# A change to a kernel

A Trainium2 kernel in raw Bass. Each change is traced through the code before it is run; then its result is given, and at the end why.

## The inputs

From the reference program:

~~~python
D_MODEL = 1024
BATCH = 1
SEQ = 256
DEPTH = 1
DEC_BATCH = 8
DEC_SEQ = 16
PAST_LEN = 128
CHUNK = 64
D_POOL = D_MODEL // 2
N_POOL_GROUPS = 4
POOL_GROUP = D_POOL // N_POOL_GROUPS
POOL_WINDOWS = (2, 4, 8, 16)
POOL_HIST = 15
N_HEADS = 8
HEAD_DIM = 64
D_ATTN = N_HEADS * HEAD_DIM
N_IDX_HEADS = 4
IDX_DIM = 64
IDX_SCALE = (IDX_DIM ** -0.5) * (N_IDX_HEADS ** -0.5)
ATTN_SCALE = HEAD_DIM ** -0.5
TOPK_MAX = 256
Q_BLOCK = 32
NUM_BUCKETS = 32
MAX_DISTANCE = 128
N_EXPERTS = 32
TOP_K = 4
D_FF = D_MODEL
SWIGLU_LIMIT = 7.0
SWIGLU_ALPHA = 1.702
MOE_BLOCK = 256
EPS = 1e-6
COL_SIZES = (D_POOL, D_ATTN, D_ATTN, D_ATTN, N_IDX_HEADS * IDX_DIM, IDX_DIM, N_IDX_HEADS, D_MODEL, D_MODEL)
D_IN = D_POOL + 3 * D_ATTN + N_IDX_HEADS * IDX_DIM + IDX_DIM + N_IDX_HEADS + 2 * D_MODEL
kernel_name = 'hybrid_pool_dsa_moe_streaming_step'
_drawn_inputs = setup_inputs
def setup_inputs(seed: int = 0) -> dict:
    key = jax.random.key(seed)
    ks = jax.random.split(key, 24)
    f32 = jnp.float32
    nrm = lambda k, shape, scale=1.0: jax.random.normal(k, shape, f32) * scale
    gain = lambda k, shape: 1.0 + 0.05 * jax.random.normal(k, shape, f32)
    return {
        'x_prompt': nrm(ks[0], (BATCH, SEQ, D_MODEL)),
        'x_sample': nrm(ks[1], (DEC_BATCH, DEC_SEQ, D_MODEL)),
        'cache_k': nrm(ks[2], (DEPTH, DEC_BATCH, PAST_LEN, N_HEADS, HEAD_DIM)),
        'cache_v': nrm(ks[3], (DEPTH, DEC_BATCH, PAST_LEN, N_HEADS, HEAD_DIM)),
        'cache_idx_k': nrm(ks[4], (DEPTH, DEC_BATCH, PAST_LEN, IDX_DIM)),
        'state_pool': nrm(ks[5], (DEPTH, DEC_BATCH, POOL_HIST, D_POOL)),
        'rel_bias': nrm(ks[6], (NUM_BUCKETS, N_HEADS), 0.2),
        'norm1_g': gain(ks[7], (DEPTH, D_MODEL)),
        'w_in': nrm(ks[8], (DEPTH, D_MODEL, D_IN), D_MODEL ** -0.5),
        'q_norm_g': gain(ks[9], (DEPTH, HEAD_DIM)),
        'k_norm_g': gain(ks[10], (DEPTH, HEAD_DIM)),
        'w_pool': nrm(ks[11], (DEPTH, N_POOL_GROUPS, POOL_GROUP, POOL_GROUP), POOL_GROUP ** -0.5),
        'pool_scale': gain(ks[12], (DEPTH, D_POOL)),
        'w_branch_pool': nrm(ks[13], (DEPTH, D_POOL, D_MODEL), D_POOL ** -0.5),
        'w_branch_attn': nrm(ks[14], (DEPTH, D_ATTN, D_MODEL), D_ATTN ** -0.5),
        'w_out': nrm(ks[15], (DEPTH, D_MODEL, D_MODEL), D_MODEL ** -0.5),
        'norm2_g': gain(ks[16], (DEPTH, D_MODEL)),
        'w_router': nrm(ks[17], (DEPTH, D_MODEL, N_EXPERTS), D_MODEL ** -0.5),
        'b_router': nrm(ks[18], (DEPTH, N_EXPERTS), 0.01),
        'w_gate_up': nrm(ks[19], (DEPTH, N_EXPERTS, D_MODEL, 2 * D_FF), D_MODEL ** -0.5),
        'b_gate_up': nrm(ks[20], (DEPTH, N_EXPERTS, 2 * D_FF), 0.02),
        'w_down': nrm(ks[21], (DEPTH, N_EXPERTS, D_FF, D_MODEL), D_FF ** -0.5),
        'b_down': nrm(ks[22], (DEPTH, N_EXPERTS, D_MODEL), 0.02),
    }
def setup_inputs(seed=0):
    import zlib
    import numpy as np
    out = dict(_drawn_inputs(seed))
    spreads = {}
    factors = {'b_gate_up': 5.496, 'b_down': 6.326}
    for name, (base, spread) in spreads.items():
        noise = np.random.default_rng([zlib.crc32(name.encode()), seed]).standard_normal(out[name].shape)
        drawn = base * np.exp(spread * noise) if base else spread * noise
        out[name] = __import__('jax').numpy.asarray(drawn.astype(out[name].dtype))
    for name, factor in factors.items():
        out[name] = (out[name] * factor).astype(out[name].dtype)
    return out
~~~

## The kernel

This version passes the check below. Parts that the changes do not touch are left out, as marked.

~~~python
from contextlib import ExitStack
import concourse.bass as bass
import numpy as np
from concourse import mybir
F32 = mybir.dt.float32
F32R = mybir.dt.float32r
I32 = mybir.dt.int32
ALU = mybir.AluOpType
ACT = mybir.ActivationFunctionType
AX = mybir.AxisListType
P = 128
D = 1024
KC = D // P
SEQ, DEC_B, DEC_S, PAST = 256, 8, 16, 128
NT = (SEQ + DEC_B * DEC_S) // P
TOK = NT * P
H, HD = 8, 64
# ... lines 18 to 23 left out
E, TOPK, FF = 32, 4, 1024
LIMIT, ALPHA = 7.0, 1.702
EPS = 1e-6
# ... lines 27 to 36 left out
SLOTS = 64
# ... lines 38 to 42 left out
PAIRS_E = E // 2
MAXPASS = TOK // SLOTS
BLOCKS = (4, 1, 2, 3, 0, 5, 6, 8, 7)
# ... lines 46 to 49 left out
STREAM = [(b, j, a) for b in range(2) for j in range(6) for a in range(2)]
GU_STEPS = 4
LAST_BANKS = (6, 7, 0, 1, 2, 3)
LAST_SPLIT = (18, 19, 20, 21, 22, 23)
# ... lines 54 to 85 left out
def flip_constants():
    group = np.kron(np.eye(H), np.eye(DEC_S)[::-1])
# ... lines 88 to 91 left out
def build(nc, I, O):
    keep = ExitStack()
    with keep:
        def sem(name):
            return keep.enter_context(nc.semaphore(name))
# ... lines 97 to 127 left out
        score = at("score", 81, [P, NT, 256])
# ... lines 129 to 166 left out
        sq2 = at("sq2", 88, [P, D])
# ... lines 168 to 178 left out
        aT = at("aT", 128, [P, KC, 2 * SLOTS])
# ... lines 180 to 182 left out
        back = at("back", 139, [P, NT, P])
# ... lines 184 to 187 left out
        eps = small[:, 0:1]
# ... lines 189 to 195 left out
        ssx2, rsx2 = small[:, 96:99], small[:, 99:102]
        MX, SM = (77, 102, 77), (85, 110, 85)
        bank = [keep.enter_context(nc.psum_tensor(f"bank{i}", [P, 512], F32)) for i in range(8)]
# ... lines 199 to 202 left out
        def bc(t, off, dims, parts=P, p0=0):
            row = int(np.prod(t.shape[1:]))
            return bass.AP(t, off + p0 * row, [[row, parts]] + [list(d) for d in dims])
        x_in = [sem(f"x_in{t}") for t in range(NT)]
        cst_in, vec_in, idx_in, bias_in, wpool_in = (sem(s) for s in ("cst_in", "vec_in", "idx_in", "bias_in", "wpool_in"))
        gates_sig, bias_set = sem("gates_sig"), sem("bias_set")
# ... lines 209 to 215 stand in the diff
        pe_small, small_out = sem("pe_small"), sem("small_out")
        qk_sums, qk_rms, qk_ready = sem("qk_sums"), sem("qk_rms"), sem("qk_ready")
        qim_ready, scores_done, relu_done, neg_ready = (sem(s) for s in ("qim_ready", "scores_done", "relu_done", "neg_ready"))
        score_ready = sem("score_ready")
        qk_turned, qkt_ready_a, qkt_ready_v = sem("qk_turned"), sem("qkt_ready_a"), sem("qkt_ready_v")
        bias_neg, logits_done, max_ready, exp_done, probs_ready = (sem(s) for s in ("bias_neg", "logits_done", "max_ready", "exp_done", "probs_ready"))
# ... lines 222 to 236 stand in the diff
        out_sem = sem("out_sem")
        out_sem_a = sem("out_sem_a")
        kout = sem("kout")
# ... lines 240 to 246 stand in the diff
        pick_ready, pickg_ready, gathered, xt_ready = (
            sem(q) for q in ("pick_ready", "pickg_ready", "gathered", "xt_ready"))
        gu_done, gu_copied_a, gu_copied_v, gu_turned, g_ready, sig_ready, gated, a_ready = (
            sem(q) for q in ("gu_done", "gu_copied_a", "gu_copied_v", "gu_turned", "g_ready", "sig_ready", "gated", "a_ready"))
        back_turned, back_ready, down_done, rows_ready, y_part, y_added = (
            sem(q) for q in ("back_turned", "back_ready", "down_done", "rows_ready", "y_part", "y_added"))
        table_set, echain = sem("table_set"), sem("echain")
        V, A, T, G = nc.vector, nc.scalar, nc.tensor, nc.gpsimd
# ... lines 255 to 262 left out
        def last_of(k, part):
            return 4 * ((k - 18) // 2) + 2 * part + k % 2
        def slot_of(k, first):
            q = place(k, first)
            if q in (4, 6, 7):
                r = (4, 6, 7).index(q)
                return ring[:, 2 * r:2 * r + 2, :].rearrange("p a n -> p (a n)")
            if q == DEPTH:
                return opener[:, :]
            return near[:, {5: 4, DEPTH + 1: 5}.get(q, q), :]
# ... lines 273 to 281 left out
        def _(sp):
# ... lines 283 to 287 left out
            def fill(u, src, cols):
                if u >= RING:
                    sp.wait_ge(*freed[u - RING])
                sp.dma_start(ring[:, u % RING, 0:cols].rearrange("p (c n) -> p c n", c=src.shape[1]),
                             src).then_inc(unit_in[u % RING], 16)
            def fill_z(k, halves=(0, 1)):
                win = I["w_in"][0].rearrange("(p c) n -> p c n", c=KC)
                c0, w = block_cols(BLOCKS[k])
                for half in halves:
                    fill(UNIT_OF[k] + half, win[:, 4 * half:4 * half + 4, c0:c0 + w], 4 * w)
            def fill_cache(u, name):
                src = I[name][0].rearrange("b s h d -> s b (h d)")
                for half in range(2):
                    fill(u + half, src[:, 4 * half:4 * half + 4, :], UCOL)
            def fill_branch(u, name):
                src = I[name][0].rearrange("(c p) n -> p c n", p=P)
                for half in range(2):
                    fill(u + half, src[:, 2 * half:2 * half + 2, :], UCOL)
            def load_x(t):
                src = I["x_prompt"][0, t * P:(t + 1) * P, :] if t < 2 else I["x_sample"].rearrange("b s d -> (b s) d")
                sp.dma_start(x[:, t, :], src).then_inc(x_in[t], 16)
# ... lines 309 to 315 left out
            sp.wait_ge(z_out, NT * 4)
            sp.wait_ge(qk_ready, NT)
            sp.dma_start(O[2][0, 0].rearrange("(t p) h d -> p t (h d)", p=P), zqk[:, 0:2, 512:]).then_inc(kout, 16)
            sp.dma_start(O[6][0].rearrange("b s h d -> (b s) (h d)"), zqk[:, 2, 512:]).then_inc(kout, 16)
            sp.dma_start(O[4][0, 0].rearrange("(t p) d -> p t d", p=P), zi[:, 0:2, 256:320]).then_inc(out_sem_a, 16)
            sp.dma_start(O[8][0].rearrange("b s d -> (b s) d"), zi[:, 2, 256:320]).then_inc(out_sem_a, 16)
            sp.dma_start(O[3][0, 0].rearrange("(t p) h d -> p t (h d)", p=P), zv[:, 0:2, :]).then_inc(out_sem_a, 16)
            sp.dma_start(O[7][0].rearrange("b s h d -> (b s) (h d)"), zv[:, 2, :]).then_inc(out_sem_a, 16)
            fill_cache(KC_U, "cache_k")
            fill_z(6)
            sp.wait_ge(z_out, NT * 5)
            sp.dma_start(O[5][0, 0], zu[P - HIST:P, 1, :]).then_inc(kout, 16)
            for b in range(DEC_B):
                sp.dma_start(O[9][0, b], zu[DEC_S * b + 1:DEC_S * (b + 1), 2, :]).then_inc(kout, 16)
# ... lines 330 to 334 left out
            src = I["w_out"][0].rearrange("(p c) n -> p c n", c=KC)
            for q in range(4):
                n, h = divmod(q, 2)
                fill(WO_U + q, src[:, 4 * h:4 * h + 4, 512 * n:512 * n + 512], UCOL)
            gu_t, dn_t = I["w_gate_up"].tensor, I["w_down"].tensor
            def source(k, group, part=0, size=SCOL):
                b, j, a = STREAM[k]
                if j < GU_STEPS:
                    return bass.AP(gu_t, group * (4 * D * 2 * FF) + ((2 * b + a) * (D * 2 * FF) + 2 * j * 2 * FF + part * size),
                                   [[KC * 2 * FF, P], [1, size]])
                return bass.AP(dn_t, group * (4 * FF * D) + ((2 * b + a) * (FF * D) + (j - GU_STEPS) * (FF // 2) * D + part * size),
                               [[4 * D, P], [1, size]])
# ... lines 347 to 352 stand in the diff
            sp.wait_ge(out_sem_a, 64)
            for k in (0, 1, 2, 3):
                load(k, 0, True)
            sp.wait_ge(ba_done, 2 * NT)
            load(5, 0, True)
            sp.wait_ge(mixt_turned, 2 * NT)
            load(6, 0, True)
            sp.wait_ge(res_done, NT)
            load(7, 0, True)
# ... lines 362 to 368 stand in the diff
            sp.wait_ge(bgu_turned, 1)
            load(4, 0, True)
            for part in range(2):
                if part == 0:
                    sp.wait_ge(row_used, 1)
                else:
                    sp.wait_ge(unit_used, 2)
                for k in (PREFETCH, PREFETCH + 1):
                    load_part(k, 0, True, part, slot_in[place(k, True)])
            for k in range(PREFETCH + 2, LOADS):
                before = HOMES.index(k - PREFETCH) if k < PREFETCH + DEPTH else k - DEPTH
                sp.wait_ge(unit_used, before + 1)
                load(k, 0, True)
            sp.wait_ge(route_ready, 1)
            turns = turns_of(sp)
            with sp.Fori(0, turns) as i:
                for k in range(LOADS):
                    sp.wait_ge(unit_used, i * LOADS + (LOADS + k - DEPTH + 1))
                    load(k, (i + 1) % (PAIRS_E // 2), False)
            for k in range(LOADS):
                if k in LAST_SPLIT and k % 2 == 0:
                    continue
                sp.wait_ge(unit_used, turns * LOADS + (LOADS + k - DEPTH + 1))
# ... lines 392 to 400 stand in the diff
                dst = O[0][0, t * P:(t + 1) * P, cols] if t < 2 else O[1].rearrange("b s d -> (b s) d")[:, cols]
                sp.wait_ge(x_done, q + 1)
                sp.dma_start(dst, x[:, t, cols]).then_inc(out_sem, 16)
            sp.wait_ge(out_sem, 16 * 2 * NT)
        @block.gpsimd
        def _(pool):
            G.memset(qim[:], 0.0).then_inc(zeros_set, 1)
# ... lines 408 to 414 left out
            for n, name in enumerate(("q_norm_g", "k_norm_g")):
                pool.dma_start(qkg[:, n, :], bass.AP(I[name].tensor, 0, [[0, P], [1, HD]])).then_inc(vec_in, 16)
            pool.dma_start(wr[:], I["w_router"][0].rearrange("(p c) e -> p c e", c=KC)).then_inc(wr_in, 16)
            pool.dma_start(brow[:], bass.AP(I["b_router"].tensor, 0, [[0, P], [1, E]])).then_inc(wr_in, 16)
# ... lines 419 to 424 left out
            pool.dma_start(biasP[:], bass.AP(scratch, P - 1, [[NREL - 1, P], [P * NREL, H], [1, 256]])).then_inc(bias_in, 16)
            for h in range(H):
                pool.dma_start(bS0[16 * h:16 * h + 16, :],
                               bass.AP(scratch, h * P * NREL + P - 1, [[NREL - 1, DEC_S], [1, PAST + DEC_S]])).then_inc(bias_in, 16)
# ... lines 429 to 437 left out
            G.memset(qblk[:], 0.0).then_inc(zeros_set, 1)
            pool.wait_ge(qk_ready, NT)
            G.memset(ext[:, :, 0:HIST], 0.0).then_inc(zeros_set, 1)
# ... lines 441 to 444 left out
            for h in range(H):
                pool.dma_start(logits[0][DEC_S * h:DEC_S * (h + 1), :, :],
                               bass.AP(neg_rows, 0, [[2 * P, DEC_S], [DEC_S * 2 * P, DEC_B], [1, 2 * P]])).then_inc(neg_in, 16)
# ... lines 448 to 451 left out
            pool.wait_ge(zeros_set, 3)
# ... lines 453 to 463 left out
        def _(act):
            act.dma_start(cst[:], I["c_keep"]).then_inc(cst_in, 16)
            act.dma_start(g1[:], I["norm1_g"][0].rearrange("(p c) -> p c", c=KC)).then_inc(cst_in, 16)
            def square_sum(t):
                act.wait_ge(x_in[t], 16)
                if t:
                    act.wait_ge(sumsq_done, t)
                A.activation(square[:], x[:, t, :], ACT.Square, accum_out=ssx[:, t:t + 1]).then_inc(sumsq_done, 1)
            act.wait_ge(cst_in, 32)
            for t in range(NT):
                act.wait_ge(ht_turned, 2 * t + 2)
                for c in range(4):
                    last = A.activation(hT[:, 4 + c, t * P:(t + 1) * P], bank[HT_BANKS[t] + 1][:, c * P:(c + 1) * P],
                                        ACT.Copy, scale=g1[:, 4 + c:5 + c])
# ... lines 478 to 484 stand in the diff
                n = BLOCKS[k]
                c0, w = block_cols(n)
                act.wait_ge(z_done, NT * k + t + 1)
                src = z_bank(k, t)
                rs = rsx[:, t:t + 1]
                if n == 0:
                    last = A.activation(zu[:, t, :], src[:, 0:w], ACT.Copy, scale=rs)
                elif n in (1, 2):
                    last = A.activation(zqk[:, t, 512 * (n - 1):512 * n], src[:, 0:w], ACT.Copy, scale=rs)
                elif n == 3:
                    last = A.activation(zv[:, t, :], src[:, 0:w], ACT.Copy, scale=rs)
                elif n == 4:
                    A.activation(zi[:, t, :], src[:, 0:GATE0 - ZI0], ACT.Copy, scale=rs)
                    last = A.activation(sg[:, t, 0:c0 + w - GATE0], src[:, GATE0 - c0:w], ACT.Copy, scale=rs)
                else:
                    last = A.activation(sg[:, t, c0 - GATE0:c0 + w - GATE0], src[:, 0:w],
                                        ACT.Copy if n in (5, 6) else ACT.Sigmoid, scale=rs)
                last.then_inc(z_out, 1)
            def cache_keys_out(part):
                act.wait_ge(pe_small, part + 1)
                A.activation(ikcT[:, 4 * part:4 * part + 4, :], bank[7 - part][:, :].rearrange("p (b s) -> p b s", b=4),
                             ACT.Copy).then_inc(small_out, 1)
# ... lines 507 to 521 left out
            A.activation(bvec[:], bank[7][0:H, 0:NREL], ACT.Copy).then_inc(small_out, 1)
            act.wait_ge(pe_small, 4)
            A.activation(qiT[:, :, 0:2 * P].rearrange("p c (t q) -> p t c q", t=2),
                         bank[6][:, :].rearrange("p (t c q) -> p t c q", t=2, c=2), ACT.Copy).then_inc(small_out, 1)
            act.wait_ge(pe_small, 5)
            A.activation(qiT[:, :, 2 * P:], bank[7][:, 0:2 * P].rearrange("p (c q) -> p c q", c=2), ACT.Copy)
            A.activation(ikT[:, 0:2 * P], bank[7][:, 2 * P:], ACT.Copy).then_inc(small_out, 1)
            z_evict(1, 1)
            act.wait_ge(pe_small, 6)
            A.activation(ikT[:, 2 * P:], bank[6][:, 0:P], ACT.Copy).then_inc(small_out, 1)
# ... lines 532 to 540 left out
            A.activation(biasS[:, P:].rearrange("p (b i) -> p b i", b=DEC_B),
                         bc(bS0, P, [(0, DEC_B), (1, DEC_S)]), ACT.Copy).then_inc(bias_set, 1)
            act.wait_ge(qk_sums, NT)
            A.activation(ssqk, ssqk, ACT.Sqrt, bias=eps, scale=1.0 / HD).then_inc(qk_rms, 1)
# ... lines 545 to 550 left out
            def softmax_exp(t):
# ... lines 552 to 554 left out
                for h in range(8):
                    last = A.activation(l[:, h, 0:nk], l[:, h, 0:nk], ACT.Exp, bias=small[:, MX[t] + h:MX[t] + h + 1],
                                        accum_out=small[:, SM[t] + h:SM[t] + h + 1])
                last.then_inc(exp_done, 1)
            def probs_out(dst, m, b, count):
                act.wait_ge(p_turned, count)
                A.activation(dst[:, 4 * m:4 * m + 4, :], bank[b][:, :].rearrange("p (c q) -> p c q", c=4),
                             ACT.Copy).then_inc(p_out_a, 1)
# ... lines 563 to 574 left out
            for g in range(NG):
                act.wait_ge(u_turned, g + 1)
                b = bank[2 + g]
                A.activation(ext[:, g, HIST:HIST + SEQ], b[:, 0:SEQ], ACT.Copy).then_inc(ext_ready, 1)
                seg = ext[:, g, HIST + SEQ:].rearrange("p (b r) -> p b r", b=DEC_B)
                A.activation(seg[:, :, HIST:], b[:, SEQ:TOK].rearrange("p (b i) -> p b i", b=DEC_B), ACT.Copy).then_inc(ext_ready, 1)
                A.activation(seg[:, :, 0:HIST], b[:, TOK:TOK + DEC_B * HIST].rearrange("p (b r) -> p b r", b=DEC_B), ACT.Copy).then_inc(ext_ready, 1)
            def cache_turned_out(r):
                for m in range(4):
                    act.wait_ge(ks_turned, 4 * r + m + 1)
                    if r and m == 0:
                        act.wait_ge(logits_done, 3)
                    A.activation(kTs[:, m, :, :], bank[2 + m][:, :].rearrange("p (c s) -> p c s", c=4),
                                 ACT.Copy).then_inc(ks_out, 1)
# ... lines 589 to 605 left out
            for g in range(NG):
                act.wait_ge(pool_done, g + 1)
                A.activation(poolT[:, g, :], bank[2 + g][:, 0:TOK], ACT.Copy, scale=pscale[:, g:g + 1]).then_inc(pool_ready, 1)
# ... lines 609 to 613 left out
            act.dma_start(g2row[:], bass.AP(I["norm2_g"].tensor, 0, [[0, P], [1, D]])).then_inc(g2_in, 16)
            for t in range(NT):
                act.dma_start(y[E * t:E * t + E, :], I["b_down"][0]).then_inc(bdn_in, 16)
            def mixed_out(t):
                for hf in range(2):
                    act.wait_ge(mixt_turned, 2 * t + hf + 1)
                    A.activation(mixT[:, 4 * hf:4 * hf + 4, t * P:(t + 1) * P],
# ... lines 621 to 629 stand in the diff
                             ACT.Copy).then_inc(x1t_a, 1)
            mixed_out(0)
# ... lines 632 to 635 left out
            x1_out(0)
            second_sum(1)
# ... lines 638 to 644 stand in the diff
            A.activation(table, eps, ACT.Exp)
            def choice_exp(t):
                act.wait_ge(top_ready, 1 + t // 2)
                A.activation(rt[:, 1, t * E:(t + 1) * E], rt[:, 0, t * E:(t + 1) * E], ACT.Exp,
                             bias=small[:, 68 + t:69 + t]).then_inc(rexp_done, 1)
            def gathered_out(n, half):
                act.wait_ge(gathered, 2 * n + (half + 1))
                A.activation(xT[:, 4 * half:4 * half + 4, :], bank[6 + half][:, :].rearrange("p (c s) -> p c s", c=4),
                             ACT.Copy).then_inc(xt_ready, 1)
# ... lines 654 to 656 left out
            A.activation(bguT[:, :, :].rearrange("p e c -> p c e"),
                         bank[5][:, :].rearrange("p (c e) -> p c e", c=16), ACT.Copy).then_inc(bgu_out, 1)
            for half in range(2):
                act.wait_ge(gathered_early, half + 1)
                A.activation(xT[:, 4 * half:4 * half + 4, :], bank[6 + half][:, :].rearrange("p (c s) -> p c s", c=4),
                             ACT.Copy).then_inc(xt_early, 1)
            choice_exp(2)
            act.wait_ge(gt_turned, 1)
            A.activation(back[0:NT * E, 0, :], bank[4][0:NT * E, 0:P], ACT.Copy).then_inc(back_ready, 1)
            act.wait_ge(bdn_in, 16 * NT)
            act.sem_inc(rows_ready, 2)
            def turn(it, lap, b, final):
                def nth(per, add):
                    return it * (2 * per) + (2 * per * lap + b * per + add)
                for q, done in ((0, 1), (1, 3), (3, 4)):
                    act.wait_ge(gu_done, nth(4, done))
                    A.activation(gu[:, 512 * q:512 * q + 512], bank[q][:, :], ACT.Copy).then_inc(gu_copied_a, 1)
                act.wait_ge(table_set, nth(1, 1))
                for h in range(2):
                    act.wait_ge(g_ready, nth(2, h + 1))
                    A.activation(aT[:, 4 * h:4 * h + 4, :], tg[:, 4 * h:4 * h + 4, :], ACT.Sigmoid, scale=ALPHA).then_inc(sig_ready, 1)
                    if not final:
# ... lines 679 to 687 stand in the diff
                table_load()
                turn(0, 0, b, False)
# ... lines 690 to 699 left out
        def _(dve):
            count = [0]
            def step(ins):
# ... lines 703 to 710 stand in the diff
                V.tensor_tensor(hT[:, 0:4, t * P:(t + 1) * P], bank[HT_BANKS[t]][:, :].rearrange("p (c q) -> p c q", c=4),
                                bc(g1, 0, [(1, 4), (0, P)]), ALU.mult).then_inc(ht_ready_v, 1)
            dve.wait_ge(rms_done, 1)
            V.reciprocal(rsx, rsx).then_inc(rs_ready, 1)
            dve.wait_ge(small_out, 6)
            dve.wait_ge(zeros_set, 1)
# ... lines 717 to 719 left out
            def score_tile(t):
# ... lines 721 to 724 left out
                s = score[:, t, 0:nk]
# ... lines 726 to 732 left out
            def select(s, nk, k, out_gt, out_eq, out_prefix):
                src = s
                rounds = (k + 7) // 8
                for r in range(rounds):
                    step(V.max(thr, src))
                    if r < rounds - 1:
                        dst = (top_a if r % 2 == 0 else top_b)[:, 0:nk]
                        step(V.match_replace(dst, thr, src, FILL))
                        src = dst
# ... lines 742 to 821 left out
            dve.wait_ge(zeros_set, 2)
# ... lines 823 to 843 left out
            probs_out(2, 2, 9)
            probs_out(3, 3, 10)
# ... lines 846 to 852 stand in the diff
                                  bank[bb][64 * half:64 * half + 64, :].rearrange("p (b c n) -> p b c n", b=4, c=PAIRS)[
                                      :, :, :, 16 * half:16 * half + 16]).then_inc(att_ready, 1)
            for m in range(2 * NT):
                t, n = divmod(m, 2)
# ... lines 857 to 862 left out
            for m in range(2 * NT):
                t, n = divmod(m, 2)
                lo_, hi_ = 512 * n, 512 * n + 512
                dve.wait_ge(ba_done, m + 1)
                step(V.tensor_tensor(mix_a[:], bank[BA_BANKS[m]][:, :], sg[:, t, D + lo_:D + hi_], ALU.mult))
# ... lines 868 to 874 stand in the diff
                                       rsx2[:, t:t + 1], g2row[:, :].rearrange("p (q c) -> p q c", c=KC), ALU.mult, ALU.mult).then_inc(h2_ready, 1)
            def add_out(m):
                n, t = divmod(m, NT)
# ... lines 878 to 880 left out
            def x1_out(t):
                dve.wait_ge(x1_turned, 2 * t + 2)
                V.tensor_copy(x1T[t][:, 4:8, :], bank[X1_BANKS[t] + 1][:, :].rearrange("p (c q) -> p c q", c=4)).then_inc(x1t_v, 1)
# ... lines 884 to 891 left out
            add_out(5)
# ... lines 893 to 901 stand in the diff
            V.memset(rt[:, 5, 0:E], 0.0)
            def tiles(ap):
                return ap.rearrange("p (t e) -> p t e", e=E)
            def choose(t0, t1):
                n, c = t1 - t0, slice(t0 * E, t1 * E)
                dve.wait_ge(route_done, t1)
                for t in range(t0, t1):
                    last = V.scalar_tensor_tensor(lg[:, t * E:(t + 1) * E], bank[ROUTE_BANKS[t]][:, t * E:(t + 1) * E], rsx2[:, t:t + 1],
# ... lines 910 to 938 left out
            def moved_on(n, pair):
                here = bc(rank, pair * 2, [(E, NT), (1, 2)])
                V.tensor_scalar(here, here, -float(SLOTS), None, ALU.add).then_inc(rank_moved, 1)
                dve.wait_ge(rank_moved, n + 1)
# ... lines 943 to 951 left out
            dve.wait_ge(pick_early, 1)
            dve.wait_ge(pick_ready, 1)
            moved_on(0, 0)
            def add_rows(value, t, h, b, done):
                dve.wait_ge(y_part, value)
# ... lines 957 to 978 left out
            def turn(it, lap, b, group, following, final, opening=False):
                def nth(per, add):
                    return it * (2 * per) + (2 * per * lap + b * per + add)
                def chain(ins, value):
                    ins.then_inc(echain, 1)
                    dve.wait_ge(echain, nth(6, value))
# ... lines 985 to 988 left out
                dve.wait_ge(pick_ready, nth(1, 1))
                V.tensor_tensor(pickg[:], pick[:], bc(gate, pair * 2, [(E, NT), (1, 2), (0, SLOTS)]),
                                ALU.mult).then_inc(pickg_ready, 1)
                if not final:
                    dve.wait_ge(pickg_ready, nth(1, 1))
                    pick_slots(nth(1, 1), following)
                dve.wait_ge(gu_done, nth(4, 2))
                V.tensor_copy(gu[:, FF:FF + 512], bank[2][:, :]).then_inc(gu_copied_v, 1)
                for h in range(2):
                    g, u, s = (m[:, 4 * h:4 * h + 4, :] for m in (tg, tu, aT))
                    dve.wait_ge(gu_turned, nth(4, 2 * h + 1))
# ... lines 1000 to 1003 left out
                    dve.wait_ge(gu_turned, nth(4, 2 * h + 2))
# ... lines 1005 to 1008 left out
                    dve.wait_ge(g_ready, nth(2, h + 1))
                    V.scalar_tensor_tensor(u, u, 1.0, g, ALU.add, ALU.mult).then_inc(gated, 1)
                    dve.wait_ge(gated, nth(2, h + 1))
# ... lines 1012 to 1021 stand in the diff
            dve.wait_ge(route_ready, 1)
            turns = turns_of(dve)
            with dve.Fori(0, turns) as i:
                group = (i + 1) % (PAIRS_E // 2)
                turn(i, 1, 0, group, group * 2 + 1, False)
                turn(i, 1, 1, group, (i + 2) % (PAIRS_E // 2) * 2, False)
            turn(turns, 1, 0, PAIRS_E // 2 - 1, PAIRS_E - 1, False)
# ... lines 1029 to 1035 stand in the diff
            def turn_x(t):
                pe.wait_ge(x_in[t], 16)
# ... lines 1038 to 1045 left out
            def z_tile(k, t, c0=0, c1=KC):
# ... lines 1047 to 1188 left out
            def turn_cache(r):
                unit_wait(pe, KC_U + r)
                for m in range(4):
# ... lines 1192 to 1194 left out
                    last.then_inc(ks_turned, 1)
# ... lines 1196 to 1232 left out
            last.then_inc(pv_done, 1)
            z_tile(7, 1)
# ... lines 1235 to 1241 stand in the diff
                pe.wait_ge(d_ready, g + 1)
                T.matmul(bank[2 + g][:, 0:SEQ], wpool[:, g, :], d[:, HIST:HIST + SEQ], start=True, stop=True)
# ... lines 1244 to 1248 left out
            def branch(m, src, u0, b):
                t, n = divmod(m, 2)
                for c in range(4):
                    o = (c % 2) * D + 512 * n
                    last = T.matmul(bank[b][:, :], src[:, c, t * P:(t + 1) * P], ring[:, (u0 + c // 2) % RING, o:o + 512],
# ... lines 1254 to 1295 left out
            def turn_x1(t):
                pe.wait_ge(x1_ready, NT + 1 + t)
                for hf in range(2):
                    for q in range(4):
                        last = T.transpose(bank[X1_BANKS[t] + hf][:, q * P:(q + 1) * P], x[:, t, 4 * hf + q::KC], ident)
                    last.then_inc(x1_turned, 1)
# ... lines 1302 to 1329 left out
            def turn_biases(first, end):
                for c in range(first, end):
                    c0 = 512 * (c // 4) + c % 4
# ... lines 1333 to 1337 left out
            def ranks_of(t0, t1, b):
                pe.wait_ge(sel_ready, 1 + t0 // 2)
                c0, c1 = t0 * E, t1 * E
# ... lines 1341 to 1378 left out
            def turn(it, lap, b, first, final):
                def nth(per, add):
                    return it * (2 * per) + (2 * per * lap + b * per + add)
# ... lines 1382 to 1386 left out
                def combine():
# ... lines 1388 to 1391 left out
                    for q in range(6):
# ... lines 1393 to 1399 left out
                        T.matmul(bank[4 + (q + 2) % 4][:, :], weights, rows, start=True, stop=True).then_inc(y_part, 1)
                def turn_back(q):
                    for c in range(4):
                        c0 = 512 * q + c
# ... lines 1404 to 1406 left out
                if not opening:
                    pe.wait_ge(back_ready, nth(1, 1))
                for j in range(GU_STEPS):
                    if j == 0:
                        pe.wait_ge(xt_ready, nth(2, 1))
                    k = 12 * b + 2 * j
                    split = final and k in LAST_SPLIT
# ... lines 1414 to 1416 left out
                    for r in range(2):
                        if split:
                            for a in range(2):
                                pe.wait_ge(last_in[last_of(k + a, r)], 16)
                        w = 2 * j + r
                        if w == 4:
                            pe.wait_ge(xt_ready, nth(2, 2))
                        for n in range(4) if w < KC - 1 else (0, 2, 1, 3):
# ... lines 1425 to 1428 left out
                            if w == KC - 1:
                                last.then_inc(gu_done, 1)
                                if n == 1:
                                    pe.wait_ge(gu_copied_a, nth(3, 1))
# ... lines 1433 to 1440 left out
                    if j == (1 if opening else 0):
                        pe.wait_ge(xt_ready, nth(2, 2))
                        combine()
                pe.wait_ge(gu_copied_v, nth(1, 1))
                turn_back(2)
                pe.wait_ge(gu_done, nth(4, 4))
                pe.sem_inc(unit_used, 2)
                if not final:
                    pe.wait_ge(pick_ready, nth(1, 2))
                    pe.wait_ge(y_added, nth(6, 6))
                    gather(0)
                pe.wait_ge(gu_copied_a, nth(3, 2))
                turn_back(1)
                pe.wait_ge(gu_copied_a, nth(3, 3))
                turn_back(3)
                if not final:
                    gather(1)
# ... lines 1458 to 1469 stand in the diff
                            for a in range(2):
                                last = T.matmul(bank[4 + n][64 * a:64 * a + 64, :], aT[:, 4 * h + c, 64 * a:64 * a + 64],
                                                slot_of(k + a, first)[:, D * c + 512 * n:D * c + 512 * n + 512],
                                                start=(h == 0 and c == 0), stop=(h == 1 and c == 3))
                            if h == 1 and c == 3:
                                last.then_inc(down_done, 1)
                    if h == 0:
                        last.then_inc(unit_used, 2)
                        pe.wait_ge(pickg_ready, nth(1, 1))
# ... lines 1479 to 1481 left out
                if not final:
# ... lines 1483 to 1497 stand in the diff
            turns = turns_of(pe)
# ... lines 1499 to 1505 left out
_OUTS = [(1, SEQ, D), (DEC_B, DEC_S, D), (1, 1, SEQ, H, HD), (1, 1, SEQ, H, HD), (1, 1, SEQ, ID), (1, 1, HIST, D_POOL),
# ... lines 1507 to 1522 left out
~~~

## The check

Each version is built for the chip and then run in the instruction-level simulator with its race detector on. The run must end, and the outputs must be finite and agree with the reference within bounds. A version can fail by a data race, a semaphore race, a deadlock, NaN or inf, wrong values, a read of memory that it has not written, or a refusal by the build. The simulator fills memory that was never written with NaN and refuses most reads of bytes that still belong to an earlier tile.

## Change 1, to the kernel above

~~~diff
--- before.py
+++ after.py
@@ -209,7 +209,7 @@
         mask_in, hist_in, bvec_out, relb_in = (sem(s) for s in ("mask_in", "hist_in", "bvec_out", "relb_in"))
         bdn_in, bgu_in, wr_in = (sem(s) for s in ("bdn_in", "bgu_in", "wr_in"))
         unit_in = [sem(f"unit_in{s}") for s in range(RING)]
-        eps_set, zeros_set = sem("eps_set"), sem("zeros_set")
+        first_set, zeros_set = sem("first_set"), sem("zeros_set")
         sumsq_done, rms_done, rs_ready = sem("sumsq_done"), sem("rms_done"), sem("rs_ready")
         ht_turned, ht_ready_a, ht_ready_v = sem("ht_turned"), sem("ht_ready_a"), sem("ht_ready_v")
         z_done, z_out = sem("z_done"), sem("z_out")
@@ -222,15 +222,15 @@
         logits_read = sem("logits_read")
         p_turned, p_out_a, p_out_v, pv_done, att_ready = (sem(s) for s in ("p_turned", "p_out_a", "p_out_v", "pv_done", "att_ready"))
         qblk_ready, ks_turned, ks_out = sem("qblk_ready"), sem("ks_turned"), sem("ks_out")
-        attd_ready, attd_turned = sem("attd_ready"), sem("attd_turned")
+        attd_ready = sem("attd_ready")
         u_turned, ext_ready, win_ready, d_ready, pool_done, pool_ready = (sem(s) for s in ("u_turned", "ext_ready", "win_ready", "d_ready", "pool_done", "pool_ready"))
         bp_done, bp_mixed, ba_done = sem("bp_done"), sem("bp_mixed"), sem("ba_done")
         mix_ready, mixt_turned, mixt_ready, res_done, x1_ready = (sem(s) for s in ("mix_ready", "mixt_turned", "mixt_ready", "res_done", "x1_ready"))
-        sumsq2, rms2, h2_ready, x1_turned, x1t_a, x1t_v, route_done = (sem(s) for s in ("sumsq2", "rms2", "h2_ready", "x1_turned", "x1t_a", "x1t_v", "route_done"))
+        h2_ready, x1_turned, x1t_a, x1t_v, route_done = (sem(s) for s in ("h2_ready", "x1_turned", "x1t_a", "x1t_v", "route_done"))
         top_ready, rexp_done, sel_ready, rank_done, count_done, route_ready, gt_turned = (sem(s) for s in ("top_ready", "rexp_done", "sel_ready", "rank_done", "count_done", "route_ready", "gt_turned"))
         bgu_turned, bgu_out = sem("bgu_turned"), sem("bgu_out")
         gates_ready, wr_scaled, prior_ready = sem("gates_ready"), sem("wr_scaled"), sem("prior_ready")
-        warm_set, pick_early = sem("warm_set"), sem("pick_early")
+        pick_early = sem("pick_early")
         gathered_early, xt_early = sem("gathered_early"), sem("xt_early")
         neg_out, neg_in, spread_ready = sem("neg_out"), sem("neg_in"), sem("spread_ready")
         vchain = sem("vchain")
@@ -240,7 +240,7 @@
         g2_in = sem("g2_in")
         last_in = [sem(f"last_in{q}") for q in range(12)]
         row_used = sem("row_used")
-        rs2_ready, gained = sem("rs2_ready"), sem("gained")
+        gained = sem("gained")
         rank_moved, last_rows, x_done = sem("rank_moved"), sem("last_rows"), sem("x_done")
         slot_in = [sem(f"slot_in{q}") for q in range(DEPTH + 2)]
         unit_used = sem("unit_used")
@@ -347,6 +347,12 @@
             def load_part(k, group, first, part, arrival):
                 size = SCOL // 2
                 sp.dma_start(slot_of(k, first)[:, part * size:(part + 1) * size], source(k, group, part, size)).then_inc(arrival, 16)
+            def load_columns(k, group, part, arrival):
+                b, j, a = STREAM[k]
+                src = bass.AP(dn_t, group * (4 * FF * D) + ((2 * b + a) * (FF * D) + (j - GU_STEPS) * (FF // 2) * D + 512 * part),
+                              [[4 * D, P], [D, 4], [1, 512]])
+                sp.dma_start(slot_of(k, False).rearrange("p (c n) -> p c n", c=4)[:, :, 512 * part:512 * part + 512],
+                             src).then_inc(arrival, 16)
             def load(k, group, first):
                 sp.dma_start(slot_of(k, first), source(k, group)).then_inc(slot_in[place(k, first)], 16)
             sp.wait_ge(mix_ready, 2 * NT)
@@ -362,7 +368,7 @@
             sp.wait_ge(res_done, 2 * NT)
             load(8, 0, True)
             sp.wait_ge(route_done, 2)
-            sp.wait_ge(sumsq2, NT)
+            sp.wait_ge(sumsq_done, 2 * NT)
             sp.wait_ge(gained, 1)
             load(9, 0, True)
             sp.wait_ge(route_done, NT)
@@ -392,9 +398,10 @@
                 if k not in LAST_SPLIT:
                     load(k, PAIRS_E // 2 - 1, False)
                 else:
+                    load_last = load_columns if k >= 22 else lambda u, group, part, arrival: load_part(u, group, False, part, arrival)
                     for part in range(2):
                         for a in range(2):
-                            load_part(k - 1 + a, PAIRS_E // 2 - 1, False, part, last_in[last_of(k - 1 + a, part)])
+                            load_last(k - 1 + a, PAIRS_E // 2 - 1, part, last_in[last_of(k - 1 + a, part)])
             for q in range(2 * NT):
                 h, t = divmod(q, NT)
                 cols = slice(512 * h, 512 * h + 512)
@@ -478,7 +485,7 @@
                 last.then_inc(ht_ready_a, 1)
                 square_sum(t)
             act.wait_ge(sumsq_done, NT)
-            act.wait_ge(eps_set, 1)
+            act.wait_ge(first_set, 1)
             A.activation(rsx, ssx, ACT.Sqrt, bias=eps, scale=1.0 / D).then_inc(rms_done, 1)
             act.wait_ge(rs_ready, 1)
             def z_evict(k, t):
@@ -621,9 +628,9 @@
                                  bank[MIXT_BANKS[t] + hf][:, :].rearrange("p (c q) -> p c q", c=4), ACT.Copy).then_inc(mixt_ready, 1)
             def second_sum(t):
                 act.wait_ge(x1_ready, NT + 1 + t)
-                A.activation(sq2[:], x[:, t, :], ACT.Square, accum_out=ssx2[:, t:t + 1]).then_inc(sumsq2, 1)
-                act.wait_ge(sumsq2, t + 1)
-                A.activation(rsx2[:, t:t + 1], ssx2[:, t:t + 1], ACT.Sqrt, bias=eps, scale=1.0 / D).then_inc(rms2, 1)
+                A.activation(sq2[:], x[:, t, :], ACT.Square, accum_out=ssx2[:, t:t + 1]).then_inc(sumsq_done, 1)
+                act.wait_ge(sumsq_done, NT + t + 1)
+                A.activation(rsx2[:, t:t + 1], ssx2[:, t:t + 1], ACT.Sqrt, bias=eps, scale=1.0 / D).then_inc(rms_done, 1)
             def x1_out(t):
                 act.wait_ge(x1_turned, 2 * t + 1)
                 A.activation(x1T[t][:, 0:4, :], bank[X1_BANKS[t]][:, :].rearrange("p (c q) -> p c q", c=4),
@@ -638,7 +645,7 @@
             x1_out(1)
             second_sum(2)
             x1_out(2)
-            act.wait_ge(rs2_ready, 1)
+            act.wait_ge(rs_ready, 2)
             act.wait_ge(gained, 1)
             A.activation(h2[:, 2, :].rearrange("p (c q) -> p q c", c=KC), xg[:, :].rearrange("p (q c) -> p q c", c=KC),
                          ACT.Copy, scale=rsx2[:, 2:3]).then_inc(h2_ready, 1)
@@ -679,9 +686,10 @@
                         gathered_out(nth(1, 1), h)
                 act.wait_ge(back_turned, nth(1, 1))
                 A.activation(back[:], bank[2][:, 0:TOK].rearrange("p (t q) -> p t q", t=NT), ACT.Copy).then_inc(back_ready, 1)
-                for q in range(1 if final else 2):
+                for q in range(2):
                     act.wait_ge(down_done, nth(2, q + 1))
-                    A.activation(y[:, 512 * q:512 * q + 512], bank[4 + q][:, :], ACT.Copy).then_inc(rows_ready, 1)
+                    w = 256 if final and q == 1 else 512
+                    A.activation(y[:, 512 * q:512 * q + w], bank[4 + q][:, 0:w], ACT.Copy).then_inc(rows_ready, 1)
             def table_load():
                 A.activation(table, eps, ACT.Sigmoid).then_inc(table_set, 1)
             for b in range(2):
@@ -703,8 +711,8 @@
                 count[0] += 1
                 ins.then_inc(vchain, 1)
                 dve.wait_ge(vchain, count[0])
-            V.memset(eps, EPS).then_inc(eps_set, 1)
-            V.memset(score[:, 0, :], 0.0).then_inc(warm_set, 1)
+            V.memset(eps, EPS).then_inc(first_set, 1)
+            V.memset(score[:, 0, :], 0.0).then_inc(first_set, 1)
             dve.wait_ge(cst_in, 32)
             for t in range(NT):
                 dve.wait_ge(ht_turned, 2 * t + 1)
@@ -846,7 +854,7 @@
             dve.wait_ge(pv_done, 3)
             for bb in range(2):
                 V.tensor_copy(attD[:, 4 * bb:4 * bb + 4, :], bank[4 + bb][:, :].rearrange("p (b q) -> p b q", b=4)).then_inc(attd_ready, 1)
-            dve.wait_ge(attd_turned, 1)
+            dve.wait_ge(ks_turned, 9)
             for bb in range(2):
                 for half in range(2):
                     V.tensor_copy(bc(attT, 2 * P + 64 * bb, [(DEC_S, 4), (TOK, PAIRS), (1, DEC_S)], 64, 64 * half),
@@ -868,7 +876,7 @@
                 V.tensor_tensor(mixed[:, t, lo_:hi_], mixed[:, t, lo_:hi_], mix_a[:], ALU.add).then_inc(mix_ready, 1)
                 dve.wait_ge(mix_ready, m + 1)
             def second_norm(t):
-                dve.wait_ge(rms2, t + 1)
+                dve.wait_ge(rms_done, t + 2)
                 dve.wait_ge(x1_ready, NT + 1 + t)
                 step(V.reciprocal(rsx2[:, t:t + 1], rsx2[:, t:t + 1]))
                 V.scalar_tensor_tensor(h2[:, t, :].rearrange("p (c q) -> p q c", c=KC), x[:, t, :].rearrange("p (q c) -> p q c", c=KC),
@@ -893,9 +901,9 @@
             dve.wait_ge(x1_ready, 2 * NT)
             V.tensor_tensor(xg[:], x[:, 2, :], g2row[:], ALU.mult).then_inc(gained, 1)
             x1_out(2)
-            dve.wait_ge(rms2, NT)
-            V.reciprocal(rsx2[:, 2:3], rsx2[:, 2:3]).then_inc(rs2_ready, 1)
-            dve.wait_ge(rs2_ready, 1)
+            dve.wait_ge(rms_done, NT + 1)
+            V.reciprocal(rsx2[:, 2:3], rsx2[:, 2:3]).then_inc(rs_ready, 1)
+            dve.wait_ge(rs_ready, 2)
             lg, ex, sel, eq, pre = (rt[:, m, :] for m in range(5))
             ranks = rank[:, :, :].rearrange("p t e -> p (t e)")
             need3 = small[:, 71:74]
@@ -1012,10 +1020,11 @@
                     dve.wait_ge(sig_ready, nth(2, h + 1))
                     V.tensor_tensor(s, u, s, ALU.mult).then_inc(a_ready, 1)
                 if final:
-                    dve.wait_ge(down_done, nth(2, 2))
-                    V.tensor_copy(y[:, 512:1024], bank[5][:, :]).then_inc(last_rows, 1)
                     for q in range(6):
                         h, t = divmod(q, NT)
+                        if q == NT:
+                            dve.wait_ge(down_done, nth(2, 2))
+                            V.tensor_copy(y[:, 768:1024], bank[5][:, 256:512]).then_inc(last_rows, 1)
                         add_rows(nth(6, 6 + q + 1), t, h, LAST_BANKS[q], x_done)
             turn(0, 0, 0, 0, 1, False, opening=True)
             turn(0, 0, 1, 0, 2, False)
@@ -1029,7 +1038,7 @@
             turn(turns, 1, 1, PAIRS_E // 2 - 1, None, True)
         @block.tensor
         def _(pe):
-            pe.wait_ge(warm_set, 1)
+            pe.wait_ge(first_set, 2)
             for _ in range(9):
                 T.matmul(bank[7][:, 0:P], score[:, 0, 0:P], score[:, 0, P:2 * P], start=True, stop=True)
             pe.wait_ge(cst_in, 32)
@@ -1235,7 +1244,7 @@
             pe.wait_ge(attd_ready, 2)
             for b in range(DEC_B):
                 last = T.transpose(bank[b // 4][:, (b % 4) * P:(b % 4 + 1) * P], attD[:, b, :], ident)
-            last.then_inc(attd_turned, 1)
+            last.then_inc(ks_turned, 1)
             pe.wait_ge(wpool_in, 16)
             for g in range(NG):
                 d = ext1[:, g, :] if g % 2 == 0 else ext2[:, g - 1, :]
@@ -1458,12 +1467,13 @@
                 for h in range(2):
                     pe.wait_ge(a_ready, nth(2, h + 1))
                     k = 12 * b + 8 + 2 * h
-                    split = final
-                    if not split:
+                    if final and h == 1:
+                        break
+                    if not final:
                         for a in range(2):
                             unit_ready(k + a)
                     for c in range(4):
-                        if split and c % 2 == 0:
+                        if final and c % 2 == 0:
                             for a in range(2):
                                 pe.wait_ge(last_in[last_of(k + a, c // 2)], 16)
                         for n in range(2):
@@ -1483,15 +1493,32 @@
                     pe.wait_ge(down_done, nth(2, 2))
                     pe.sem_inc(unit_used, 2)
                 else:
-                    pe.wait_ge(back_ready, nth(1, 2))
-                    for q in range(6):
-                        h, t = divmod(q, NT)
-                        if q == 0:
+                    def columns(n, c0, c1):
+                        for c in range(c0, c1):
+                            for a in range(2):
+                                last = T.matmul(bank[4 + n][64 * a:64 * a + 64, :], aT[:, 4 + c, 64 * a:64 * a + 64],
+                                                slot_of(22 + a, False)[:, D * c + 512 * n:D * c + 512 * n + 512],
+                                                start=False, stop=(c == 3))
+                        if c1 == 4:
+                            last.then_inc(down_done, 1)
+                    def combine_last(n):
+                        for t in range(NT):
+                            T.matmul(bank[LAST_BANKS[NT * n + t]][:, :], back[:, t, :], y[:, 512 * n:512 * n + 512],
+                                     start=True, stop=True).then_inc(y_part, 1)
+                    for n in range(2):
+                        for a in range(2):
+                            pe.wait_ge(last_in[last_of(22 + a, n)], 16)
+                        if n == 0:
+                            columns(0, 0, 4)
+                        else:
+                            columns(1, 0, 2)
+                            pe.wait_ge(back_ready, nth(1, 2))
                             pe.wait_ge(rows_ready, nth(2, 3))
-                        if q == NT:
+                            combine_last(0)
+                            columns(1, 2, 4)
+                            pe.wait_ge(rows_ready, nth(2, 4))
                             pe.wait_ge(last_rows, 1)
-                        T.matmul(bank[LAST_BANKS[q]][:, :], back[:, t, :], y[:, 512 * h:512 * h + 512],
-                                 start=True, stop=True).then_inc(y_part, 1)
+                            combine_last(1)
             for b in range(2):
                 turn(0, 0, b, True, False)
             pe.wait_ge(route_ready, 1)
~~~

### Trace

1. The hunks, in order.
- `eps_set` becomes `first_set`. `attd_turned`, `sumsq2`, `rms2`, `warm_set` and `rs2_ready` are dropped.
- SP gains `load_columns`, and waits on `sumsq_done` 2·NT. Units 22 and 23 of the last group load by column halves.
- ACT waits `first_set` 1. `second_sum` uses `sumsq_done` and `rms_done`, and the h2 step waits `rs_ready` 2.
- ACT in the final turn now also copies `bank[5][:, 0:256]` to `y[:, 512:768]`.
- DVE makes both first memsets increment `first_set`, and waits `ks_turned` 9, `rms_done` t+2 and NT+1, and `rs_ready` 2. Its final y copy shrinks to `bank[5][:, 256:512]` and moves to q == NT.
- PE waits `first_set` 2, and the attD transposes increment `ks_turned`. The final down projection splits into `columns` and `combine_last`.

2. `first_set`: can the ACT wait for 1 be met by the wrong memset? Both increments sit on VectorE, eps first and score second. That queue is strict FIFO, so value 1 means eps is written. PE waits for 2, which covers both. This one is sound.

3. `sumsq_done`: ACT raises it to 3 in `square_sum`, then to 4, 5, 6 in `second_sum`. The waits are `NT + t + 1` = 4, 5, 6, and SP waits 6. Every increment comes from ACT. `square_sum(t)` still waits t, and `act.wait_ge(sumsq_done, NT)` precedes the second series. The counts agree.

4. `rms_done`: 1 from the first Sqrt, then 2, 3, 4. DVE waits 1, then t+2 = 2 and 3 for tiles 0 and 1, then NT+1 = 4. `rs_ready`: DVE makes it 1, then 2; ACT waits 1, then 2. Each value has a single source in queue order.

5. `ks_turned`: `turn_cache(r)` adds 4 for each of r = 0, 1, giving 8, and the ACT waits `4 * r + m + 1` end at 8. The attD transposes add the ninth. PE matmuls complete in program order, so DVE's 9 means the attD transposes are done, provided the calls of `turn_cache` come first. Those calls are in lines left out. ACT's printed waits need two calls, and attD follows `pv_done`, so nothing printed contradicts this.

6. `load_columns` for k = 23: SP calls it for units 22 and 23, parts 0 and 1. The source starts at the same down base plus 512·part, with dims `[4D, P], [D, 4], [1, 512]`. The old form took 4096 contiguous elements per partition in two parts of 2048, that is four rows of 1024. The destination view `(c n)` with c = 4 has n = 1024, sliced at 512·part. PE reads `D * c + 512 * n`, so part and n correspond. The last dim is contiguous, at 2 KiB a run.

7. Arrival semaphores: `last_of(22, 0)` = 8, `last_of(23, 0)` = 9, and part 1 gives 10 and 11. PE waits exactly these per n. Each semaphore has one DMA of 16. Units 20 and 21 keep `load_part` through the lambda, whose argument order matches `load_part(u, group, False, part, arrival)`. PE waits `c // 2` for them. While part 1 is in flight, PE reads only columns 0 to 511 of each row, which are disjoint bytes.

8. Final down projection: h = 0 runs c = 0..3 with start at c = 0 for banks 4 and 5, and raises `unit_used`. At h = 1 the `a_ready` wait is executed and then the loop breaks. `columns(0, 0, 4)` accumulates into bank 4 with start False and raises `down_done` to its first value. `columns(1, 0, 2)` and `columns(1, 2, 4)` finish bank 5. In between, `combine_last(0)` starts groups in banks 6, 7 and 0. `first_mm` clears only its own bank, so bank 5's bits survive.

9. Are banks 6, 7 and 0 free earlier than before? The in-turn `combine()` wrote banks 6, 7, 4, 5, 6, 7. DVE's six additions are in left-out lines. No left-out lines fall between the second `gated` wait and `a_ready`, or between `a_ready` and `if final`, so they precede the last `a_ready` increment in DVE order. PE waits that increment before `combine_last(0)`. Bank 0's ACT copy was waited through `gu_copied_a`. Enough is visible to accept the reuse.

10. Liveness. ACT waits `down_done` 1, copies bank 4, and `rows_ready` reaches nth(2, 3), since `sem_inc(rows_ready, 2)` offset it. PE runs `combine_last(0)` and `y_part` reaches 7, 8, 9 relative to the turn. DVE adds q = 0, 1, 2, then waits `down_done` 2, which PE raises without needing DVE. ACT raises nth(2, 4), DVE raises `last_rows`, and `combine_last(1)` runs. There is no cycle. SP's `x_done` order is unchanged.

11. The y buffer: `combine_last(0)` reads columns 0:512 while ACT writes 512:768 and DVE 768:1024. `combine_last(1)` waits both writers. Bytes of y are ordered.

12. Bank 5 itself: who reads it, and when? ACT does `act.wait_ge(down_done, nth(2, q + 1))` with q = 1, then reads `bank[4 + q][:, 0:w]`, w = 256, all 128 partitions. DVE does `dve.wait_ge(down_done, nth(2, 2))`, then reads `bank[5][:, 256:512]`, all 128 partitions. Both are released by the same increment. Does another wait separate them? ACT's increments `rows_ready`, which DVE does not wait on here. DVE's increments `last_rows`, which only PE waits on. DVE's `y_part` waits concern `combine_last(0)`, which is issued before bank 5 is finished. ACT also had to finish its bank 4 copy before that, so both engines stand ready at `down_done` 2. Nothing orders the pair.

13. Does disjointness by columns help? The Trainium skill's "PSUM — Partial Sum Buffer" says that two engines on one bank and 32-partition quadrant at once raise `PSUM_COLLISION`, reads against reads included and disjoint columns too, and that readers mostly get wrong data. Here all four quadrants of bank 5 are shared. Before the change ACT read bank 4 and DVE read bank 5, so this pair is new. Likewise `gu` copies use banks 0, 1, 3 on ACT and 2 on DVE, and `x1_out` splits by bank.

14. Weighing: the merged semaphores, column loads, accumulation groups and y ordering all hold. The remaining fault is the unordered ACT and DVE access to bank 5 in the final turn, which arises on the natural schedule. The doubt is whether the detector counts two reads of disjoint columns as a bank conflict; if it does not, the values are right and the version would pass. The forecast is a PSUM bank conflict reported as a data race.

Verdict before the run: it fails with a data race (chance of passing: 42 in 100).

### Result

The version failed with a data race.

~~~text
PsumBankConflict: PSUM bank conflict (core 0): Activation READ(bank5) and the earlier DVE READ(bank5) both use PSUM bank 5, partitions 0-31, and nothing orders them: the earlier instruction is DVE instruction #586 and engine Activation is only synchronized with DVE instructions through #582.
Prior Instruction I-2138 : DVE TensorCopy wait:S[down_done]>=R[DVE_tmp_2118] out=[dt.float32@y_123_set+768:[[1024, 128], [1, 256]]] in=[dt.float32@bank5_set+256:[[512, 128], [1, 256]]]  update:S[last_rows]++1
Current Instruction I-1141 : ACT Activation wait:S[down_done]>=R[Activation_tmp_1132] out=[dt.float32@y_123_set+512:[[1024, 128], [1, 256]]] in=[dt.float32@bank5_set:[[512, 128], [1, 256]], 0, 1, 0] func=ActivationFunctionType.Copy  update:S[rows_ready]++1
~~~

## Trying a fix

Steps 12 and 13 found this fault. I-1141 is ACT's `q == 1` copy, I-2138 is DVE's `last_rows` copy #586; Activation knows DVE only through #582. With both copies kept as they are, a repair needs an edge between them. Making DVE wait on `rows_ready` leaves ACT free to start at `down_done`.

~~~diff
--- before.py
+++ after.py
@@ -1025,4 +1025,5 @@
                         if q == NT:
                             dve.wait_ge(down_done, nth(2, 2))
+                            dve.wait_ge(rows_ready, nth(2, 4))
                             V.tensor_copy(y[:, 768:1024], bank[5][:, 256:512]).then_inc(last_rows, 1)
                         add_rows(nth(6, 6 + q + 1), t, h, LAST_BANKS[q], x_done)
~~~

ACT's copy of `bank[5][:, 0:256]` raises `rows_ready` to `nth(2, 4)`, the count PE already uses, so DVE reads bank 5 only after that copy. Only ACT's printed lines raise this semaphore. ACT needs nothing from DVE's copy, and PE has raised `down_done` before either, so no cycle appears. The split of columns stays. The remaining risk is a conflict in banks 6, 7 or 0, reused early, that the first report hid behind left-out additions. Chance of passing: 90 in 100.

The patched version passed the check.

The run confirms that the edge from ACT's copy to DVE's closes the reported conflict, and it showed no hidden conflict in banks 6, 7 or 0; the patched version was not run on a chip. The patch cures the fault. It gives up only the overlap of the two bank 5 copies; the column split and `combine_last(0)` between the `columns` calls remain. The kept `down_done` wait is now implied by `rows_ready`.

## Why change 1 failed

The rule that decides the case comes from the PSUM page: access is judged by bank and 32-partition quadrant, not by column. Before the change ACT's loop was `range(1 if final else 2)`, so in the final turn it read only bank 4 for `y` and DVE alone read bank 5. A chip would be harmed whenever the two reads overlap; whether this pair does was not run there.

The trace in hindsight. Step 12 decided it, with step 13 supplying the rule that disjoint columns do not help.

Step 12 does not support its words "both engines stand ready at `down_done` 2": the finished bank 4 copy speaks for ACT only. DVE must first finish three `add_rows`, q = 0, 1, 2, behind `y_part` values 7, 8, 9 of the turn, and nothing printed makes PE wait for them. DVE may therefore arrive later. The absence of an order holds, but step 14's "arises on the natural schedule" was not shown; the report needs only a missing order, not an overlap in time.

Steps 5 and 9 rest on left-out lines. The patched version kept both uses and passed.

The first result settles step 14's doubt: the checker does count two reads of disjoint columns as a bank conflict.

To carry over. When a PSUM evacuation is split between ScalarE and VectorE, check that the halves lie in different banks or different 32-partition quadrants, or that one read waits for the other; disjoint columns released by one shared semaphore value are not enough.
